# A change to a kernel

A Trainium2 kernel in Tile. Each change is traced through the code before it is run; then its result is given, and at the end why.

## The inputs

From the reference program:

~~~python
D_MODEL = 1024
BATCH = 1
SEQ = 256
DEPTH = 2
D_NSA = 512
D_LRU = 512
D_CONV = 512
D_MIX = D_NSA + D_LRU + D_CONV
HEAD_DIM = 64
N_HEADS = D_NSA // HEAD_DIM
N_KV = 2
N_REP = N_HEADS // N_KV
KV_W = N_KV * HEAD_DIM
L_CMP = 32
S_CMP = 16
CMP_HIDDEN = 256
L_SLC = 64
K_SEL = 16
WINDOW = 512
Q_BLOCK = 128
N_BRANCH = 3
ROPE_THETA = 10000.0
LRU_BLOCKS = 8
LRU_BLOCK_W = D_LRU // LRU_BLOCKS
LRU_CONV = 4
LRU_C = 8.0
CONV_K = 31
EPS = 1e-6
NEG = -1e30
FORCE = 1e4
COL_SIZES = (D_NSA, KV_W, KV_W, KV_W, KV_W, KV_W, KV_W, N_HEADS * N_BRANCH,
             D_NSA, D_LRU, D_LRU, D_CONV, D_CONV, D_CONV)
N_IN = D_NSA * 2 + KV_W * 6 + N_HEADS * N_BRANCH + D_LRU * 2 + D_CONV * 3
DEPTH_2 = 1
GRID_W = 64
CTX_LEN = 256
N_MOD = 6
MLA_HEADS = 4
MLA_Q_RANK = 256
MLA_KV_RANK = 128
MLA_NOPE = 128
MLA_ROPE = 64
MLA_V = 128
MLA_QK = MLA_NOPE + MLA_ROPE
ROPE_AXIS = MLA_ROPE // 2
ROPE_BASE = 10000.0
ML_HEADS = 4
ML_QK = 64
ML_V = 128
ML_CHUNK = 64
CONV_W = 3
PEER_HEADS = 8
def setup_inputs(seed=0):
    out = dict(first_inputs(seed))
    for name, value in second_inputs(seed + 1).items():
        if name != "x":
            out[name + "_2"] = value
    return out
def setup_inputs(seed=0):
    import zlib
    import numpy as np
    out = dict(_drawn_inputs(seed))
    spreads = {}
    factors = {'norm_g': 3.872,
     'b_gate': 8.0,
     'cmp_pos': 8.0,
     'lru_b_a': 8.0,
     'lru_b_i': 8.0,
     'conv_dw_b': 3.957,
     'conv_ln_g': 6.725,
     'conv_ln_b': 7.409,
     'final_g': 2.676,
     'b_ada_2': 5.685,
     'g_norm1_2': 8.0,
     'g_cq_2': 8.0,
     'g_ckv_2': 8.0,
     'g_qn_2': 8.0,
     'g_kn_2': 8.0,
     'b_igate_2': 64.0,
     'g_mlstm_2': 64.0,
     'g_norm2_2': 29.051}
    for name, (base, spread) in spreads.items():
        noise = np.random.default_rng([zlib.crc32(name.encode()), seed]).standard_normal(out[name].shape)
        drawn = base * np.exp(spread * noise) if base else spread * noise
        out[name] = __import__('jax').numpy.asarray(drawn.astype(out[name].dtype))
    for name, factor in factors.items():
        out[name] = (out[name] * factor).astype(out[name].dtype)
    return out
~~~

## The kernel

This version passes the check below. Parts that the changes do not touch are left out, as marked.

~~~python
import numpy as np
import concourse.bacc as bacc
import concourse.bass as bass
import concourse.tile as tile
from concourse import mybir
from concourse.bass_utils import run_bass_kernel_spmd
F32 = mybir.dt.float32
F32R = mybir.dt.float32r
BF = mybir.dt.bfloat16
F16 = mybir.dt.float16
I32 = mybir.dt.int32
U32 = mybir.dt.uint32
AF = mybir.ActivationFunctionType
ALU = mybir.AluOpType
AX = mybir.AxisListType
PSUM = bass.MemoryType.PSUM
T = 256
D = 1024
EPS = 1e-6
NEG = -1e30
MAGIC = 1597463007.0
QC, KCC, VCC, KSC, VSC, KWC, VWC, GC, ZNC, UC, ZLC, GAC, GBC, ZCC = (
# ... lines 23 to 37 left out
CN = {}
_o = 0
for _n, _w in (("ident", 128), ("ones", 128), ("cmask", 128), ("rmask", 128), ("perm1", 128), ("perm2", 128),
               ("ltri", 128), ("utri", 128), ("iota", 128), ("cos2", 256), ("sin2", 256), ("bd4", 4),
               ("id32", 32), ("cmpm", 32), ("cmpv", 2), ("invf", 1), ("sel0", 1), ("sel1", 1), ("half", 2)):
    CN[_n] = (_o, _o + _w)
    _o += _w
NCN = _o
def _ktile(w, n):
    k, m = w.shape
    return w.reshape(k // 128, 128, m // n, n).transpose(2, 1, 0, 3)
def _pk(w):
    return w.reshape(w.shape[0] // 128, 128, w.shape[1]).transpose(1, 0, 2)
def _vec(v):
    return v.reshape(-1, 128).T
def constants():
    c = np.zeros((128, NCN), np.float32)
    def put(name, v):
        a, b = CN[name]
        c[:, a:b] = v
    p = np.arange(128)
    put("ident", np.eye(128))
    put("ones", 1.0)
    put("cmask", np.where(p[None, :] > p[:, None], NEG, 0.0))
    put("rmask", np.where(p[None, :] < p[:, None], NEG, 0.0))
    def perm(blk):
        m = np.zeros((128, 128))
        half = blk // 2
        for b in range(0, 128, blk):
            for i in range(half):
                m[b + half + i, b + i] = -1.0
                m[b + i, b + half + i] = 1.0
        return m
# ... lines 71 to 88 left out
        tt = b * 128 + p
# ... lines 90 to 96 left out
HP = [g * 4 + j for j in range(4) for g in range(2)]
def pack(inp):
# ... lines 99 to 137 left out
    def put(l, name, v):
        a, b = PB1[name]
        pb[l, :, a:b] = v
# ... lines 141 to 154 left out
    def put2(name, v):
        a, b = PB2[name]
        pb2[:, a:b] = v
# ... lines 158 to 161 left out
    put2("gckv", _vec(f["g_ckv_2"][0]))
    for nm, src in (("gq", "g_qn_2"), ("gk", "g_kn_2")):
        g = f[src][0]
        put2(nm + "n", g[:128, None])
        put2(nm + "r", np.concatenate([g[128:], g[128:]])[:, None])
# ... lines 167 to 197 left out
P = dict(np=5, glu=14, kv=35, kk=40, q=41, cmp=46, cmpd=5, w1n=62, cv0=32, cvd=35, att=57, attd=5, mix=137, woa=131, ln=145, pw2=160, wob=138, mod=5, ll=25000, sl=6000, nm=3, mt=(62, 80, 170, 243, 270), sp=29, L0=10, L1=196, S=369, B=504, u0=10, cx=125, h1=2, h2=6, X=16, lri=37, lnk=7, tp=2, tq=0, ta=0, ml=40, mld=2.6, rt=36, g0=-32, ga=104, gb=161, gc=157)
ORDER = [",0,C1c,E2,,3s,B,,DF,Aw,x,,y,zp,q,,,", "C,0,c1,2F3w,,D,E,sB,,,,Ax,y,z,p,q,,"]
PATTERN = "mmcmcccmmmcccmmcmaaaa"
def program(tc, A, dbg=lambda *a: None, stop=99):
# ... lines 202 to 204 left out
    def at(us):
        tc.cur_priority = 1000 + int(us * 1000)
    def mk(p, shape, dt=F32, tag=None, bufs=None):
        cnt[0] += 1
        kw = {} if bufs is None else {"bufs": bufs}
        return p.tile(list(shape), dt, name=f"{tag}_{cnt[0]}", tag=tag, **kw)
    def mm(out, lhsT, rhs, start, stop):
        return pe.matmul(out, lhsT, rhs, start=start, stop=stop)
    def tr(out, in_, ident):
        pe.transpose(out, in_, ident)
    def stt(out, a, s, b, op0, op1, e=None):
        return (e or dve).scalar_tensor_tensor(out, a, s, b, op0=op0, op1=op1)
    def ts(out, a, s1, s2, op0, op1=ALU.bypass, e=None):
        return (e or dve).tensor_scalar(out, a, s1, s2, op0=op0, op1=op1)
    def tt(out, a, b, op, e=None):
        return (e or dve).tensor_tensor(out, a, b, op=op)
    mul, add, sub = ALU.mult, ALU.add, ALU.subtract
    at(0)
    cp = tc.alloc_tile_pool(name="cp", bufs=1)
    wp = tc.alloc_tile_pool(name="wp", bufs=1)
    XT = mk(cp, [128, 8, T], tag="XT")
# ... lines 226 to 229 left out
    def C(name):
        a, b = CN[name]
        return cst[:, a:b]
    ident, ones = C("ident"), C("ones")
# ... lines 234 to 239 left out
    def P1(l, name):
        a, b = PB1[name]
        return pb1[l][:, a:b]
    def P2(name):
        a, b = PB2[name]
        return pb2[:, a:b]
# ... lines 246 to 249 left out
    LOAD_LEAD, SPLIT_LEAD = P["ll"], P["sl"]
    NRAW, NSP, NWA, NWM = 5, 3, 2, 2
    def wload(src, shape, tag="w", bufs=NRAW, pl=wp):
        p = tc.cur_priority
        tc.cur_priority = max(p - LOAD_LEAD, 2000)
        w = mk(pl, shape, tag=tag, bufs=bufs)
        nc.sync.dma_start(w, src)
        tc.cur_priority = p
        return w
    def wsplit(src, shape, tag="w"):
        w = wload(src, shape, tag)
        p = tc.cur_priority
        tc.cur_priority = max(p - SPLIT_LEAD, 0)
        hi = mk(wp, shape, F32R, tag=tag + "h", bufs=NSP)
        act.activation(hi, w, AF.Copy)
        lo = mk(wp, shape, F32R, tag=tag + "l", bufs=NSP)
        if first_splits:
            with tc.issue_after(first_splits.pop()):
                ins = tt(lo, w, hi.bitcast(F32), sub)
        else:
            ins = tt(lo, w, hi.bitcast(F32), sub)
        tc.cur_priority = p
        if taps:
            behind(ins.ins, P["tp"] if p < 1000 * P["L1"] else P["tq"])
        return hi, lo
    first_splits = []
    taps = []
    def behind(ins, n):
        p = tc.cur_priority
        tc.cur_priority = p + 100000
        with tc.issue_after(ins):
            for _ in range(int(n)):
                if taps:
                    taps.pop(0)()
        tc.cur_priority = p
    def mm3(out, pairs, first=True, last=True, late=False):
        n = len(pairs)
        for i, (ah, al, bh, bl) in enumerate(pairs):
            mm(out, ah, bh, first and i == 0, False)
            if late:
                mm(out, al, bh, False, False)
            else:
                mm(out, ah, bl, False, False)
                mm(out, al, bh, False, last and i == n - 1)
        if late:
            for i, (ah, al, bh, bl) in enumerate(pairs):
                mm(out, ah, bl, False, last and i == n - 1)
    def rsqrt(p, v, shape, tag, bufs=2):
# ... lines 298 to 303 left out
        for _ in range(3):
# ... lines 305 to 312 left out
    ps = tc.alloc_tile_pool(name="ps", bufs=2, space=PSUM)
    PB = dict(acc=2, acx=1, s=2, t=1, o=1, c=1)
    turn = [0, 0]
    def psum(tag, shape):
        if tag == "acc":
            turn[1] = (turn[1] + 1) % 3
            tag = "acx" if turn[1] == 0 else "acc"
        return mk(ps, shape, tag=tag, bufs=PB[tag])
    def tpsum(shape):
        turn[0] ^= 1
        return psum("to"[turn[0]], shape)
# ... lines 324 to 326 left out
        acc = psum("s", [128, T])
# ... lines 328 to 343 left out
    def token_sums(p, srcs, scales=None):
        r, c = total(p, srcs, True, scales)
        acc = psum("s", [128, 2])
        for b in range(2):
            mm(acc[:, b:b + 1], r[:, b * 128:b * 128 + 128], ones[0:c, 0:1], True, True)
        return acc
    scaled = []
    def spread(p, y):
        bc = psum("t", [128, T])
        for b in range(2):
            dg = mk(p, [128, 128], tag="dg", bufs=2)
            ts(dg, ident, y[:, b:b + 1], None, mul)
            mm(bc[:, b * 128:b * 128 + 128], ones, dg, True, True)
        return bc
    def norm_rstd(p, srcs, dim, eps=EPS):
        return rstd(p, token_sums(p, srcs), dim, eps)
    def rstd(p, acc, dim, eps=EPS):
        v = mk(p, [128, 2], tag="nv", bufs=2)
        ts(v, acc, 1.0 / (32 * dim), eps, mul, add)
        return spread(p, rsqrt(p, v, [128, 2], "n"))
    hh = mk(cp, [128, 8, T], F32R, tag="hh")
    hl = mk(cp, [128, 8, T], F32R, tag="hl")
    def norm_apply(p, src, gain, shift=None, hi=None, lo=None, bc=None):
        if bc is None:
            bc = norm_rstd(p, [src[:, k] for k in range(8)], D)
# ... lines 369 to 391 left out
    b1 = tc.alloc_tile_pool(name="b1", bufs=1)
    lo64, hi64, full = slice(0, 64), slice(64, 128), slice(0, 128)
    def slot(tag, n, dt=F32, bufs=1):
        return mk(b1, [128, SLOTS[tag]], dt, tag=tag, bufs=bufs)[:, 0:n]
    SLOTS = dict(g1=2048, g2=2048, g3=2048, g4=2048, g5=2048, g6=2048, gz4=1024, cz=1024, lu=2180, cs=512, silc=258,
# ... lines 397 to 420 left out
    def tables():
# ... lines 422 to 427 left out
        BIG = 12582912.0
        HALFPI = 1.5707963267948966
        PI_IN = 3.1415925
# ... lines 431 to 448 left out
        act.activation(ab, ab, AF.Ln, bias=1.0)
# ... lines 450 to 465 left out
    def layer(l, L, hook=lambda n: None):
        at(L)
        last = norm_apply(b1, XT, P1(l, "ng"))
# ... lines 469 to 474 left out
        def proj2(i, t=None):
            acc = psum("acc", [128, 2, T])
            for q in range(2):
                if t is not None:
                    at(L + t + 2.6 * q)
                wh, wl = wsplit(A["w1"][l, i + q], [128, 8, 128])
                mm3(acc[:, q], [(wh[:, k], wl[:, k], hh[:, k], hl[:, k]) for k in range(8)], late=i == 0)
            if t is not None:
                at(L + t + 5.2)
            return acc
        def rope(acc, n, outs):
            u = mk(b1, [128, 2, T], tag="tmp2", bufs=2)
            act.activation(u[:, 0:n], acc[:, 0:n], AF.Copy)
            rot = psum("s", [128, 2, T])
            mm(rot[:, 0:n], C("perm1"), u[:, 0:n], True, True)
            t2 = mk(b1, [128, 2, T], tag="tmp2b", bufs=2)
            tt(t2[:, 0:n], rot[:, 0:n], sinT[:, None, :].broadcast_to([128, n, T]), mul)
            tt(u[:, 0:n], u[:, 0:n], cosT[:, None, :].broadcast_to([128, n, T]), mul)
            for dst, sl in outs:
                tt(dst, u[sl, 0:n], t2[sl, 0:n], add)
# ... lines 495 to 514 left out
        for a, src in ((0, kcr[:, 0]), (1, kv[:, 1])):
# ... lines 516 to 565 left out
        def lru_in(i, t):
            u = proj2(8 + i, t)
            act.activation(ul[:, i:i + 2, 3:], u, AF.Copy)
# ... lines 569 to 607 left out
        def lru_gates(i):
            act.activation(xc[:, i], ul[:, i, 0:T], AF.Identity, scale=lcw[:, i * 4:i * 4 + 1], bias=lcb[:, i:i + 1])
            for j in range(1, 4):
                stt(xc[:, i], ul[:, i, j:j + T], lcw[:, i * 4 + j:i * 4 + j + 1], xc[:, i], mul, add)
            rp = psum("s", [128, 2, T])
            for w in range(2):
                mm(rp[:, w], wai[:, w, i], xc[:, i], True, True)
            act.activation(tha[:, i], rp[:, 0], AF.Tanh, scale=0.5, bias=hba[l][:, i:i + 1])
            act.activation(thi[:, i], rp[:, 1], AF.Tanh, scale=0.5, bias=hbi[l][:, i:i + 1])
# ... lines 617 to 633 left out
        def zpair(i):
            acc = proj2(20 + i)
            th = mk(b1, [128, 2, T], tag="tmp2", bufs=2)
            act.activation(th, acc, AF.Tanh, scale=0.5)
            stt(gz[:, i:i + 2] if i < 8 else gzc[:, i - 8:i - 6], th, 1.0, acc, add, mul)
# ... lines 639 to 645 left out
            def weights(bi, hs):
                w = mk(b1, [128, 8], tag="gsb", bufs=3)[:, hs]
                dve.reciprocal(w, sums[:, bi, hs])
                tt(w, w, gate[b][:, bi, hs], mul)
                return w
# ... lines 651 to 714 left out
        def pick(i):
            return (hh, hl, i) if i < 8 else (mch, mcl, i - 8)
        def msplit(i, src):
            h, lo, j = pick(i)
            act.activation(h[:, j:j + 2], src, AF.Copy)
            tt(lo[:, j:j + 2], src, h[:, j:j + 2].bitcast(F32), sub)
# ... lines 721 to 739 left out
        def conv_proj(n, pw):
            acc = psum("acc", [128, 2, T])
            for q in range(2):
                for k in range(4):
                    mm(acc[:, q], pw[k // 2][:, k % 2, (n + q) * 128:(n + q + 1) * 128], cv[:, k], k == 0, k == 3)
            stt(gzc[:, n:n + 2], acc, 0.5, gzc[:, n:n + 2], mul, mul)
            msplit(8 + n, gzc[:, n:n + 2])
# ... lines 747 to 749 left out
        def load_pw():
            pw.extend(wload(A["pw2"][l, :, k:k + 2], [128, 2, 512], "wa", NWA, b1) for k in (0, 2))
# ... lines 752 to 794 left out
    modt = mk(cp, [128, 48, 2], tag="modt")
    sc0 = mk(cp, [128, 8], tag="sc0")
    mg = {}
# ... lines 798 to 801 left out
        def prep():
            nc.sync.dma_start(pb2, A["pb2"])
            cT = P2("c").rearrange("p (k w) -> p k w", w=2)
            pool.memset(sc, 0.0)
            s2 = sc[:, :, 0:2]
            act.activation(s2, cT, AF.Tanh, scale=0.5)
            stt(s2, s2, 1.0, cT, add, mul)
            ts(s2, s2, 0.5, None, mul)
            act.activation(sc0, sc[:, :, 0], AF.Copy)
# ... lines 811 to 833 left out
    def modsum(acc, m, k):
        w = wload(A["wada"][m, k], [128, 4, 256]).rearrange("p j c -> p (j c)")
        s = sc0[:, k:k + 1]
        if k == 0 and m != 5:
            ts(acc, w, s, None, mul)
        else:
            stt(acc, w, s, acc, mul, add)
# ... lines 841 to 856 left out
    def second(C0, S):
# ... lines 858 to 860 left out
        CX = slot("g1", 2048).rearrange("p (k t) -> p k t", k=8)
# ... lines 862 to 864 left out
        H = [(chh, chl), (hh, hl)]
# ... lines 866 to 874 left out
        def proj(w, tiles, t):
            acc = psum("acc", [128, 2, T])
            h, lo = H[w]
            for q, i in enumerate(tiles):
                at(t + 2.6 * q)
                wh, wl = wsplit(A["w2t"][i], [128, 8, 128])
                mm3(acc[:, q], [(wh[:, k], wl[:, k], h[:, k], lo[:, k]) for k in range(8)], late=w == 1 and i < 2)
            at(t + 2.6 * len(tiles))
            return acc
        def natural(name, w, t):
            accs = [psum("acc", [128, 512]) for _ in range(2)]
            h, lo = H[w]
            for i, k0 in enumerate(range(0, 8, 2)):
                at(t + 2.6 * i)
                wh, wl = wsplit(A[name][:, k0:k0 + 2], [128, 2, 512])
                for b in range(2):
                    bs = slice(b * 128, b * 128 + 128)
                    mm3(accs[b], [(h[:, k, bs], lo[:, k, bs], wh[:, k - k0], wl[:, k - k0]) for k in (k0, k0 + 1)],
                        k0 == 0, k0 == 6)
            return accs
        yield
        GT = mk(b1, [128, 4, 16], tag="GT")
# ... lines 897 to 907 left out
        def conv3(acc, i, outs):
            u = cu[ci[0] % 3]
            ci[0] += 1
            act.activation(u[:, 1:T + 1], acc, AF.Copy)
            y = mk(b1, [128, T], tag="tmp", bufs=3)
            act.activation(y, u[:, 0:T], AF.Copy, scale=cqk[:, 3 * i:3 * i + 1])
            for j in (1, 2):
                stt(y, u[:, j:j + T], cqk[:, 3 * i + j:3 * i + j + 1], y, mul, add)
            th = mk(b1, [128, T], tag="tmp", bufs=3)
            act.activation(th, y, AF.Tanh, scale=0.5)
            for dst, sl in outs:
                stt(dst, th[sl], 1.0, y[sl], add, mul)
        def gates(w, acc):
            gt = slot("hidr", T)[0:16]
            act.copy(gt, acc[64:80])
            gp = psum("t", [128, 2, 16])
            for b in range(2):
                tr(gp[:, b], gt[:, b * 128:b * 128 + 128], ident[0:16, 0:16])
            tt(GT[:, 2 * w:2 * w + 2], gp, bif[:, None, :].broadcast_to([128, 2, 16]), add)
        def kvr(w, t):
            acc = proj(w, (2, 7), t)
            act.activation(ckv[:, w], acc[:, 0], AF.Copy)
            gates(w, acc[:, 1])
            act.activation(skr[0:64, w], acc[0:64, 1], AF.Square)
            for sl in (lo64, hi64):
                act.activation(krr[sl, w], acc[0:64, 1], AF.Copy, scale=P2("gkr")[lo64])
        def keys(w, t):
            acc = proj(w, (5, 6), t)
            for r in range(2):
                conv3(acc[:, r], 2 + r, [(km[:, r, w], full)])
        def values(w, t):
            for b, acc in enumerate(natural("w2v", w, t)):
                act.activation(va[:, w * 2 + b, :, 0:128], acc.rearrange("p (h v) -> p h v", v=128), AF.Copy)
# ... lines 941 to 946 left out
        acc = psum("s", [128, T])
# ... lines 948 to 955 left out
        acc = psum("s", [128, 2, 2])
# ... lines 957 to 968 left out
        bc = spread(b1, y1)
# ... lines 970 to 979 left out
        X = S + P["X"]
# ... lines 981 to 983 left out
        def rope2(u, dst):
            rot = psum("s", [128, T])
            mm(rot, C("perm2"), u, True, True)
            t1 = mk(b1, [128, T], tag="tmp", bufs=3)
            tt(t1, u, C("cos2"), mul)
            t2 = mk(b1, [128, T], tag="tmp", bufs=3)
            tt(t2, rot, C("sin2"), mul)
            tt(dst, t1, t2, add)
# ... lines 992 to 996 left out
        act.activation(lf, lf, AF.Ln, bias=1.0)
# ... lines 998 to 1001 left out
        before = {0: (((1, 2, 3), (0, 1, 2)), ((2, 3), (0, 1)), ((3,), (0,))),
                  1: (((0, 2), (1, 3)), ((3,), (0,)), ((2, 3), (0, 1)), ((2,), (1,)))}
        def tiles(v, ix, dl):
            return v[:, ix[0]:ix[-1] + 1:(ix[1] - ix[0] if len(ix) > 1 else 1), dl]
# ... lines 1006 to 1047 left out
        bc = norm_rstd(b1, [cq[:, k] for k in range(2)], 256)
# ... lines 1049 to 1082 left out
        act.activation(u, accr, AF.Copy, scale=P2("gqr"))
# ... lines 1084 to 1111 left out
        for b, acc in enumerate(natural("w2o", 1, X + 31)):
# ... lines 1113 to 1130 left out
        for q in range(4):
            tr(rp[:, q * 128:q * 128 + 128], rk[:, q * 4:q * 4 + 4], ident)
        rkh, rkl = slot("blk", 512, F32R)[0:4], slot("cw2", 512, F32R)[0:4]
        act.activation(rkh, rp, AF.Copy)
        tt(rkl, rp, rkh.bitcast(F32), sub)
        for h in range(4):
            bc = psum("s", [128, 512])
            one = id8[0:4, h:h + 1].broadcast_to([4, 128])
            mm(bc, one, rkh, True, False)
            mm(bc, one, rkl, False, True)
            tt(kn[:, h], kn[:, h], bc, mul)
            hs = (lo64, hi64)[h % 2]
            tt(krz[hs, h], krf[hs], bc[hs], mul)
        pTs = slot("wa", 1024, bufs=NWA).rearrange("p (k t) -> p k t", k=4)
        def mla():
            for h in range(4):
                for b in range(2):
                    bs = slice(b * 128, b * 128 + 128)
                    s = psum("s", [128, 512])
                    mm(s, qn[:, h, bs], kn[:, h], True, False)
                    mm(s, qr[:, h // 2, bs], krz[:, h], False, True)
                    mx = mk(b1, [128, 2], tag="mmx", bufs=4)
                    dve.tensor_reduce(mx[:, 0:1], s, axis=AX.X, op=ALU.max)
                    rqc = rq[:, b * 4 + h:b * 4 + h + 1]
                    stt(mx[:, 1:2], mx[:, 0:1], -1.0, rqc, mul, mul)
                    pr = slot(("blk", "cw2")[b], 512)
                    sm = mk(b1, [128, 1], tag="msm", bufs=4)
                    act.activation(pr, s, AF.Exp, bias=mx[:, 1:2], scale=rqc, accum_out=sm)
                    dve.reciprocal(sm, sm)
                    ts(pr, pr, sm, None, mul)
                    pT = tpsum([128, 4, 128])
                    for kt in range(4):
                        tr(pT[:, kt], pr[:, kt * 128:(kt + 1) * 128], ident)
                    act.activation(pTs[:, :, bs], pT, AF.Copy)
                    yield
                o = psum("acc", [128, T])
                for kt in range(4):
                    mm(o, vml[:, kt, h * 128:(h + 1) * 128], pTs[:, kt], kt == 0, kt == 3)
                act.activation(chh[:, h], o, AF.Copy)
                tt(chl[:, h], o, chh[:, h].bitcast(F32), sub)
        hs = [slot(t, 512).rearrange("p (h v) -> p h v", h=4) for t in ("vsw", "kv")]
        def finish(r):
            ss = mk(b1, [128, 2, 2], tag="ss", bufs=2)
            for b in range(2):
                for e in range(2):
                    junk = mk(b1, [128, 128], tag="dg", bufs=2)
                    act.activation(junk, hs[b][:, 2 * r + e], AF.Square, accum_out=ss[:, b, e:e + 1])
            ss = ss.rearrange("p b e -> p (b e)")
            ts(ss, ss, 1.0 / 128, EPS, mul, add)
            y = rsqrt(b1, ss, [128, 4], "rl", 2)
            ts(y, y, 0.5, None, mul)
            rs = slice(2 * r, 2 * r + 2)
            for b in range(2):
                bs = slice(b * 128, b * 128 + 128)
                hv = hs[b][:, rs]
                tt(hv, hv, y[:, 2 * b:2 * b + 2, None].broadcast_to([128, 2, 128]), mul)
                hf = hv.rearrange("p h v -> p (h v)")
                tt(hf, hf, so[b][:, 256 * r:256 * r + 256], mul)
                tp = tpsum([128, 2, 128])
                for h in range(2):
                    tr(tp[:, h], hv[:, h], ident)
                act.activation(chh[:, 4 + 2 * r:6 + 2 * r, bs], tp, AF.Copy)
                tt(chl[:, 4 + 2 * r:6 + 2 * r, bs], tp, chh[:, 4 + 2 * r:6 + 2 * r, bs].bitcast(F32), sub)
        def cells():
            for r in range(2):
                qk = mk(cp, [128, 4, 2, T], tag=("hh", "hl")[r])
                for q in range(4):
                    acc = psum("acc", [128, 2, T])
# ... lines 1199 to 1201 left out
                for d in range(2):
                    W = []
                    g6 = slot("g6", 2048).rearrange("p (e q t c) -> p e q t c", e=2, q=4, t=2) if d else None
                    for e in range(2):
# ... lines 1206 to 1213 left out
                        E = g6[:, e] if d else slot("wm", 1024, bufs=NWM).rearrange("p (q t c) -> p q t c", q=4, t=2)
                        for q in range(2):
                            act.activation(E[:, q], mb[:, :, 0], AF.Exp, scale=-1.0, bias=av[:, q, dh:dh + 1])
                        if d == 0:
                            spec = ((2, slice(0, 2), m4[:, 1:3]), (3, slice(1, 2), m4[:, 3:4]))
                        else:
                            spec = ((2, slice(0, 1), m4[:, 1:2]), (3, slice(0, 2), m4[:, 0::3]))
                        for q, sl, src in spec:
                            act.activation(E[:, q, sl], src, AF.Exp, scale=-1.0, bias=av[:, q, dh:dh + 1])
                        q4 = qk[:, :, e].rearrange("p q (t c) -> p q t c", c=128)
                        tt(E[:, 0:2], E[:, 0:2], q4[:, 0:2], mul)
                        for q, sl, src in spec:
                            tt(E[:, q, sl], E[:, q, sl], q4[:, q, sl], mul)
                        W.append(E)
# ... lines 1228 to 1245 left out
                finish(r)
        gt1 = modt[:, 16:24, 0]
        def project(j):
            for n2 in range(4):
                wh, wl = wsplit(A["wo2"][j, n2], [128, 4, 256])
                acc = psum("acc", [128, 2, T])
                for q in range(2):
                    s = slice(q * 128, q * 128 + 128)
                    mm3(acc[:, q], [(wh[:, k, s], wl[:, k, s], chh[:, 4 * j + k], chl[:, 4 * j + k]) for k in range(4)])
                    n = n2 * 2 + q
                    stt(XT[:, n], acc[:, q], gt1[:, n:n + 1], XT[:, n], mul, add)
                yield
        steps = dict(m=mla(), c=cells(), a=project(0), x=modparts())
        n = 0
        for c in PATTERN:
# ... lines 1261 to 1263 left out
        for c in "mcxa":
            for _ in steps[c]:
                pass
        dbg("mix", chh.bitcast(F32))
        at(X + 93)
# ... lines 1269 to 1274 left out
        for q in range(2):
            for k in range(8):
                mm(bp[:, q:q + 1], w0[q][:, k], modt[:, 24 + k, 0:1], k == 0, k == 7)
        b0 = mk(b1, [128, 2], tag="nv4")
        act.activation(b0, bp, AF.Copy)
# ... lines 1280 to 1284 left out
        for q in range(2):
            act.activation(w0h[:, q], w0[q], AF.Copy)
            tt(w0l[:, q], w0[q], w0h[:, q].bitcast(F32), sub)
        xh = slot("g1", 2048, F32R).rearrange("p (k t) -> p k t", k=8)
        xl = slot("g5", 2048, F32R).rearrange("p (k t) -> p k t", k=8)
        at(X + 100)
        for n, _ in enumerate(project(1)):
            at(X + 101.5 + 2.6 * n)
            for k in (2 * n, 2 * n + 1):
                gk = mg["pr"][:, k:k + 1]
                act.activation(xh[:, k], XT[:, k], AF.Copy, scale=gk)
                stt(xl[:, k], XT[:, k], gk, xh[:, k].bitcast(F32), mul, sub)
            at(X + 100 + 2.6 * (n + 1))
        dbg("x2", XT)
        at(X + 111)
        ssum = token_sums(b1, [XT[:, k] for k in range(8)])
        v = mk(b1, [128, 2], tag="nv", bufs=2)
        ts(v, ssum, 1.0 / (32 * D), EPS, mul, add)
# ... lines 1303 to 1315 left out
        for b in range(2):
            for q in range(2):
                mm(sp[:, b, q], qs[:, q, b * 128:b * 128 + 128], sk0[:, q], True, True)
            stt(sca0[:, b], sp[:, b], y[:, b:b + 1], kb, mul, add)
        hh = mk(cp, [128, 8, T], F32R, tag="hh")
        hl = mk(cp, [128, 8, T], F32R, tag="hl")
        act.activation(rs2, y, AF.Copy)
        b1.release()
    def peer(B):
        pp = tc.alloc_tile_pool(name="pp", bufs=1, reuse_waits="tile")
        def pst(tag, shape):
            if tag == "v":
                turn[1] = (turn[1] + 1) % 4
                tag = ("acx", "c", "o", "t")[turn[1]]
            else:
                tag = dict(u="acc", g="s")[tag]
            return mk(ps, shape, tag=tag, bufs=PB[tag])
        at(B - 20)
        sk = mk(pp, [128, 16, 128], tag="sk")
        nc.sync.dma_start(sk, A["subk"])
        identr = mk(pp, [128, 128], F32R, tag="identr")
        act.activation(identr, ident, AF.Copy)
        hn = [mk(pp, [128, D], tag=f"hn{b}") for b in range(2)]
        eix = [mk(pp, [128, 8, 16], U32, tag=f"eix{b}") for b in range(2)]
        gat = [mk(pp, [128, 8, 16], tag=f"gat{b}") for b in range(2)]
        sca = mk(pp, [128, 7, 2, 2, 128], tag="sca")
        def scores(h, t):
            acc = pst("u", [128, 2, T])
            for q in range(2):
                at(t + 2.6 * q)
                wh, wl = wsplit(A["wpq"][2 * h + q], [128, 8, 128])
                mm3(acc[:, q], [(wh[:, k], wl[:, k], hh[:, k], hl[:, k]) for k in range(8)])
            at(t + 5.2)
            qs = mk(pp, [128, 2, T], tag="qs", bufs=2)
            act.activation(qs, acc, AF.Copy)
            sp = pst("g", [128, 2, 2, 128])
            for b in range(2):
                for q in range(2):
                    mm(sp[:, b, q], qs[:, q, b * 128:b * 128 + 128], sk[:, 2 * h + q], True, True)
            act.activation(sca[:, h - 1], sp, AF.Copy)
        def normed():
            bc = psum("t", [128, T])
            for b in range(2):
                dg = mk(pp, [128, 128], tag="dg", bufs=3)
                ts(dg, ident, rs2[:, b:b + 1], None, mul)
                mm(bc[:, b * 128:b * 128 + 128], ones, dg, True, True)
            t = mk(pp, [128, 2 * D], tag="G", bufs=NG).rearrange("p (k t) -> p k t", k=8)
            for k in range(8):
                stt(t[:, k], XT[:, k], mg["pr"][:, k:k + 1], bc, mul, mul)
                sh = modt[:, 24 + k, 0:1]
                act.activation(hh[:, k], t[:, k], AF.Identity, bias=sh)
            for k in range(8):
                stt(hl[:, k], t[:, k], modt[:, 24 + k, 0:1], hh[:, k].bitcast(F32), add, sub)
        def natural():
            for b in range(2):
                for d in range(2):
                    acc = pst("u", [128, 4, 128])
                    for k in range(4):
                        for i, x in enumerate((hh, hl)):
                            last = mm(acc[:, k], x[:, d * 4 + k, b * 128:b * 128 + 128], identr, i == 0, i == 1)
                    act.activation(hn[b][:, d * 512:d * 512 + 512], acc.rearrange("p a b -> p (a b)"), AF.Copy)
            return last
        def subscores(h, b, p):
            return sca0[:, b, p] if h == 0 else sca[:, h - 1, b, p]
        def decode(pos, si, n, c, out):
            pi = mk(pp, [128, 2, 16], U32, tag="pi", bufs=2)[:, :, 0:n]
            yield ts(pi[:, 0], pos, c.bit_length() - 1, None, ALU.logical_shift_right)
            yield ts(pi[:, 1], pos, c - 1, None, ALU.bitwise_and)
            pf = mk(pp, [128, 2, 16], tag="pf", bufs=2)[:, :, 0:n]
            yield dve.tensor_copy(pf, pi)
            sif = mk(pp, [128, 2, 16], tag="sif", bufs=2)[:, :, 0:c]
            yield dve.tensor_copy(sif, si[:, :, 0:c])
            oh = mk(pp, [128, 512], tag="oh", bufs=1)[:, 0:2 * n * c].rearrange("p (w k c) -> p w k c", w=2, k=n)
            io = C("iota")[:, None, 0:c].broadcast_to([128, n, c])
            if n == 16:
                yield tt(oh.rearrange("p w k c -> p (w k) c"), C("iota")[:, None, 0:c].broadcast_to([128, 2 * n, c]),
                         pf.rearrange("p w k -> p (w k)")[:, :, None].broadcast_to([128, 2 * n, c]), ALU.is_equal)
            else:
                for w in range(2):
                    yield tt(oh[:, w], io, pf[:, w, :, None].broadcast_to([128, n, c]), ALU.is_equal)
            for w in range(2):
                yield tt(oh[:, w], oh[:, w], sif[:, w, None, :].broadcast_to([128, n, c]), mul)
            ij = mk(pp, [128, 2, 16], tag="ij", bufs=2)[:, :, 0:n]
            if n == 16:
                yield dve.tensor_reduce(ij.rearrange("p w k -> p (w k)"), oh.rearrange("p w k c -> p (w k) c"),
                                        axis=AX.X, op=add)
            else:
                for w in range(2):
                    yield dve.tensor_reduce(ij[:, w], oh[:, w], axis=AX.X, op=add)
            yield stt(out, ij[:, 0], 128.0, ij[:, 1], mul, add)
        def routing(h, b):
            def top16(v, ix, src, n, part=(0, 1)):
                if 0 in part:
                    yield dve.max(v[:, 0:8], src)
                    yield dve.max_index(ix[:, 0:8], v[:, 0:8], src)
                if 1 in part:
                    w = mk(pp, [128, n], tag="tmp", bufs=2)
                    yield dve.match_replace(w, v[:, 0:8], src, -3e38)
                    yield dve.max(v[:, 8:16], w)
                    yield dve.max_index(ix[:, 8:16], v[:, 8:16], w)
            first = h == 0 and b == 0
            sv = mk(pp, [128, 2, 16], tag="sv", bufs=2)
            si = mk(pp, [128, 2, 16], U32, tag="si", bufs=2)
            best = mk(pp, [128, 16], tag="best", bufs=2)
            pos = mk(pp, [128, 16], U32, tag="pos", bufs=2)
            e = eix[b][:, h]
            for p in range(2):
                yield from top16(sv[:, p], si[:, p], subscores(h, b, p), 128, (0,) if first else (0, 1))
            if first:
                c8 = mk(pp, [128, 8, 8], tag="c8")
                yield tt(c8, sv[:, 0, 0:8, None].broadcast_to([128, 8, 8]),
                         sv[:, 1, None, 0:8].broadcast_to([128, 8, 8]), add)
                yield from top16(best, pos, c8.rearrange("p a b -> p (a b)"), 64, (0,))
                yield from decode(pos[:, 0:8], si, 8, 8, e[:, 0:8])
                yield None
                for p in range(2):
                    yield from top16(sv[:, p], si[:, p], subscores(h, b, p), 128, (1,))
            cand = mk(pp, [128, 16, 16], tag="cand", bufs=1)
            yield tt(cand, sv[:, 0, :, None].broadcast_to([128, 16, 16]),
                     sv[:, 1, None, :].broadcast_to([128, 16, 16]), add)
            yield from top16(best, pos, cand.rearrange("p a b -> p (a b)"), 256, (1,) if first else (0, 1))
            if first:
                yield from decode(pos[:, 8:16], si, 8, 16, e[:, 8:16])
            else:
                yield from decode(pos, si, 16, 16, e)
            g = gat[b][:, h]
            yield ts(g, best, best[:, 0:1], None, sub)
            sm = mk(pp, [128, 1], tag="sm", bufs=2)
            act.activation(g, g, AF.Exp, accum_out=sm)
            yield dve.reciprocal(sm, sm)
            yield ts(g, g, sm, None, mul)
        xn = XT.rearrange("p k t -> p (k t)").rearrange("p (b d) -> p b d", b=2)
        def residual(held):
            xp = [pst("v", [128, 4, 128]) for _ in range(4)]
            for b in range(2):
                for k in range(8):
                    with tc.issue_after(held.ins):
                        tr(xp[b * 2 + k // 4][:, k % 4], XT[:, k, b * 128:b * 128 + 128], ident)
            for i in range(4):
                act.activation(xn[:, i // 2, (i % 2) * 512:(i % 2) * 512 + 512],
                               xp[i].rearrange("p a b -> p (a b)"), AF.Copy)
        vacc = []
        side = []
        def experts(h, b, t, nside, chunks):
            if not vacc:
                vacc.extend(pst("v", [128, 512]) for _ in range(4))
            c = 0
            for n in chunks:
                s = mk(pp, [128, 4], tag="s", bufs=3)
                rows = []
                for j in range(n):
                    k = c + j
                    at(t + PICK * k)
                    G = mk(pp, [128, 2 * D], tag="G", bufs=NG)
                    pool.indirect_dma_start(out=G, out_offset=None, in_=A["uv"],
                                            in_offset=bass.IndirectOffsetOnAxis(ap=eix[b][:, h, k:k + 1], axis=0))
                    at(t + PICK * k + 6)
                    with tc.issue_after(placed.ins):
                        dot = dve.scalar_tensor_tensor(G[:, 0:D], G[:, 0:D], 1.0, hn[b], op0=mul, op1=mul,
                                                       accum_out=s[:, j:j + 1])
                    rows.append(G)
                    if j == n - 1:
                        act.activation(s[:, 0:n], s[:, 0:n], AF.Gelu)
                        w = mk(pp, [128, 4], tag="w4", bufs=3)
                        tt(w[:, 0:n], s[:, 0:n], gat[b][:, h, c:c + n], mul)
                    with tc.issue_after(dot.ins):
                        for _ in range(nside):
                            while side and next(side[0], 0) == 0:
                                side.pop(0)
                for j, G in enumerate(rows):
                    dg = mk(pp, [128, 128], tag="dg", bufs=3)
                    act.activation(dg, ident, AF.Copy, scale=w[:, j:j + 1])
                    for d in range(2):
                        mm(vacc[b * 2 + d], dg, G[:, D + d * 512:D + d * 512 + 512], h == 0 and c + j == 0,
                           h == 7 and c + j == 15)
                c += n
        PICK, NG = 2.5, 9
        U0 = B + P["u0"]
        at(B)
        fast = routing(0, 0)
        for ins in fast:
            if ins is None:
                break
            found = ins
        at(B + 2)
        with tc.issue_after(found.ins):
            normed()
        at(B + 7)
        with tc.issue_after(found.ins):
            for ins in fast:
                placed = ins
        at(B + 8)
        held = natural()
        first_splits.extend([found.ins] * 2)
        scores(1, B + 9)
        at(B + 16)
        residual(held)
        gtb = mk(pp, [128, 2, 512], tag="gtb")
        gs = mk(pp, [128, D], tag="gs")
        at(B + 10)
        pool.memset(gs, 0.0)
        nc.sync.dma_start(gs[0:1], A["bgate"])
        def gate_sums():
            for k in range(8):
                modsum(gs, 5, k)
                yield 1
            for hf in range(2):
                gp = pst("g", [128, 512])
                mm(gp, ones, gs[:, hf * 512:hf * 512 + 512], True, True)
                act.activation(gtb[:, hf], gp, AF.Copy)
        def finish(b):
            fin = mk(pp, [128, 2 * D], tag="G", bufs=NG)
            for d in range(2):
                o = fin[:, d * 512:d * 512 + 512]
                tt(o, vacc[b * 2 + d], gtb[:, d], mul)
                yield 1
                tt(o, o, xn[:, b, d * 512:d * 512 + 512], add)
                nc.sync.dma_start(A["out"][b * 128:b * 128 + 128, d * 512:d * 512 + 512], o)
                yield 1
        for r in range(16):
            nxt = [routing(q % 8, q // 8) for q in ((1, 2) if r == 0 else (r + 2,)) if q < 16]
            side[0:0] = nxt
            if r == 3:
                side.append(gate_sums())
            if r == 10:
                side.append(finish(0))
            if r < 6:
                scores(r + 2, U0 + 16 * PICK * r - 12)
            experts(r % 8, r // 8, U0 + 16 * PICK * r, 4 if r == 0 else 2, (4, 4, 4, 4) if r < 15 else (4, 4, 4, 2, 1, 1))
            at(U0 + 16 * PICK * (r + 1))
            while side and (side[0] in nxt or r in (6, 12)):
                for _ in side.pop(0):
                    pass
        at(U0 + 16 * PICK * 16 + 20)
        for _ in finish(1):
            pass
        pp.release()
    steps = modulation()
    at(P["mod"])
    steps.pop(0)()
    def hook(n, l):
        if n == 0:
            if l == 1:
                next(two)
            return
        for i in range(min(int(P["nm"]), len(steps)) if l == 0 else len(steps)):
            at(P["mt"][int(P["np"]) - len(steps)])
            steps.pop(0)()
    layer(0, P["L0"], lambda n: hook(n, 0))
    two = second(P["L1"] + P["cx"], P["S"])
    layer(1, P["L1"], lambda n: hook(n, 1))
    for _ in two:
        pass
    peer(P["B"])
    ps.release()
    wp.release()
    cp.release()
def kernel(**inputs):
    packed = pack(inputs)
    nc = bacc.Bacc("TRN2", target_bir_lowering=False, num_devices=1)
    A = {k: nc.dram_tensor(k, v.shape, mybir.dt.from_np(v.dtype), kind="ExternalInput").ap() for k, v in packed.items()}
    A["out"] = nc.dram_tensor("out", (T, D), F32, kind="ExternalOutput").ap()
    with tile.TileContext(nc, schedule_with_timeline_sim=True) as tc:
        program(tc, A)
    r = run_bass_kernel_spmd(nc, [packed], core_ids=[0])
    return np.asarray(r.results[0]["out"]).reshape(1, T, D)
~~~

## The check

Each version is built for the chip and then run in the instruction-level simulator with its race detector on. The run must end, and the outputs must be finite and agree with the reference within bounds. A version can fail by a data race, a semaphore race, a deadlock, NaN or inf, wrong values, a read of memory that it has not written, or a refusal by the build. The simulator fills memory that was never written with NaN and refuses most reads of bytes that still belong to an earlier tile. Tile gives a tile its slot at its first write; tiles of one tag take their slots in the order in which the code first writes them, while other ready work may be reordered; a deadlock over slots is found when the kernel is built.

## Change 1, to the kernel above

~~~diff
--- before.py
+++ after.py
@@ -1,3 +1,4 @@
+from contextlib import nullcontext
 import numpy as np
 import concourse.bacc as bacc
 import concourse.bass as bass
@@ -1339,12 +1340,13 @@
         eix = [mk(pp, [128, 8, 16], U32, tag=f"eix{b}") for b in range(2)]
         gat = [mk(pp, [128, 8, 16], tag=f"gat{b}") for b in range(2)]
         sca = mk(pp, [128, 7, 2, 2, 128], tag="sca")
-        def scores(h, t):
+        def scores(h, t, held=None):
             acc = pst("u", [128, 2, T])
             for q in range(2):
                 at(t + 2.6 * q)
                 wh, wl = wsplit(A["wpq"][2 * h + q], [128, 8, 128])
-                mm3(acc[:, q], [(wh[:, k], wl[:, k], hh[:, k], hl[:, k]) for k in range(8)])
+                with tc.issue_after(held.ins) if held else nullcontext():
+                    mm3(acc[:, q], [(wh[:, k], wl[:, k], hh[:, k], hl[:, k]) for k in range(8)])
             at(t + 5.2)
             qs = mk(pp, [128, 2, T], tag="qs", bufs=2)
             act.activation(qs, acc, AF.Copy)
@@ -1359,22 +1361,28 @@
                 dg = mk(pp, [128, 128], tag="dg", bufs=3)
                 ts(dg, ident, rs2[:, b:b + 1], None, mul)
                 mm(bc[:, b * 128:b * 128 + 128], ones, dg, True, True)
-            t = mk(pp, [128, 2 * D], tag="G", bufs=NG).rearrange("p (k t) -> p k t", k=8)
+            t = [mk(wp, [128, 4, 256], tag="w", bufs=NRAW) for _ in range(2)]
             for k in range(8):
-                stt(t[:, k], XT[:, k], mg["pr"][:, k:k + 1], bc, mul, mul)
-                sh = modt[:, 24 + k, 0:1]
-                act.activation(hh[:, k], t[:, k], AF.Identity, bias=sh)
-            for k in range(8):
-                stt(hl[:, k], t[:, k], modt[:, 24 + k, 0:1], hh[:, k].bitcast(F32), add, sub)
-        def natural():
-            for b in range(2):
-                for d in range(2):
-                    acc = pst("u", [128, 4, 128])
-                    for k in range(4):
+                o = t[k // 4][:, k % 4]
+                stt(o, XT[:, k], mg["pr"][:, k:k + 1], bc, mul, mul)
+                act.activation(o, o, AF.Identity, bias=modt[:, 24 + k, 0:1])
+            return t
+        def halves(t):
+            for k in range(0, 8, 2):
+                src = t[k // 4][:, k % 4:k % 4 + 2]
+                act.activation(hh[:, k:k + 2], src, AF.Copy)
+                tt(hl[:, k:k + 2], src, hh[:, k:k + 2].bitcast(F32), sub)
+        def natural(b, t=None):
+            bs = slice(b * 128, b * 128 + 128)
+            for d in range(2):
+                acc = pst("u", [128, 4, 128])
+                for k in range(4):
+                    if t is None:
                         for i, x in enumerate((hh, hl)):
-                            last = mm(acc[:, k], x[:, d * 4 + k, b * 128:b * 128 + 128], identr, i == 0, i == 1)
-                    act.activation(hn[b][:, d * 512:d * 512 + 512], acc.rearrange("p a b -> p (a b)"), AF.Copy)
-            return last
+                            mm(acc[:, k], x[:, d * 4 + k, bs], identr, i == 0, i == 1)
+                    else:
+                        tr(acc[:, k], t[d][:, k, bs], ident)
+                act.activation(hn[b][:, d * 512:d * 512 + 512], acc.rearrange("p a b -> p (a b)"), AF.Copy)
         def subscores(h, b, p):
             return sca0[:, b, p] if h == 0 else sca[:, h - 1, b, p]
         def decode(pos, si, n, c, out):
@@ -1444,16 +1452,13 @@
             act.activation(g, g, AF.Exp, accum_out=sm)
             yield dve.reciprocal(sm, sm)
             yield ts(g, g, sm, None, mul)
-        xn = XT.rearrange("p k t -> p (k t)").rearrange("p (b d) -> p b d", b=2)
-        def residual(held):
-            xp = [pst("v", [128, 4, 128]) for _ in range(4)]
-            for b in range(2):
-                for k in range(8):
-                    with tc.issue_after(held.ins):
-                        tr(xp[b * 2 + k // 4][:, k % 4], XT[:, k, b * 128:b * 128 + 128], ident)
-            for i in range(4):
-                act.activation(xn[:, i // 2, (i % 2) * 512:(i % 2) * 512 + 512],
-                               xp[i].rearrange("p a b -> p (a b)"), AF.Copy)
+        def residual(b):
+            for d in range(2):
+                xp = pst("u", [128, 4, 128])
+                cells = XT[:, 4 * d:4 * d + 4, b * 128:b * 128 + 128]
+                for k in range(4):
+                    tr(xp[:, k], cells[:, k], ident)
+                act.activation(cells, xp, AF.Copy)
         vacc = []
         side = []
         def experts(h, b, t, nside, chunks):
@@ -1479,15 +1484,24 @@
                         w = mk(pp, [128, 4], tag="w4", bufs=3)
                         tt(w[:, 0:n], s[:, 0:n], gat[b][:, h, c:c + n], mul)
                     with tc.issue_after(dot.ins):
-                        for _ in range(nside):
+                        for _ in range(nside if h or b or c else 0):
                             while side and next(side[0], 0) == 0:
                                 side.pop(0)
+                if h == 0 and b == 0 and c == 0:
+                    at(t + 6)
+                    with tc.issue_after(dot.ins):
+                        halves(tokens)
+                    first_splits.extend([dot.ins] * 2)
                 for j, G in enumerate(rows):
                     dg = mk(pp, [128, 128], tag="dg", bufs=3)
                     act.activation(dg, ident, AF.Copy, scale=w[:, j:j + 1])
                     for d in range(2):
-                        mm(vacc[b * 2 + d], dg, G[:, D + d * 512:D + d * 512 + 512], h == 0 and c + j == 0,
-                           h == 7 and c + j == 15)
+                        last = mm(vacc[b * 2 + d], dg, G[:, D + d * 512:D + d * 512 + 512], h == 0 and c + j == 0,
+                                  h == 7 and c + j == 15)
+                if h == 0 and b == 0 and c == 0:
+                    scores(1, t + 8, last)
+                if h == 0 and b == 0 and c == 4:
+                    scores(2, t + 20)
                 c += n
         PICK, NG = 2.5, 9
         U0 = B + P["u0"]
@@ -1499,17 +1513,13 @@
             found = ins
         at(B + 2)
         with tc.issue_after(found.ins):
-            normed()
-        at(B + 7)
+            tokens = normed()
+        at(B + 3)
         with tc.issue_after(found.ins):
             for ins in fast:
                 placed = ins
-        at(B + 8)
-        held = natural()
-        first_splits.extend([found.ins] * 2)
-        scores(1, B + 9)
-        at(B + 16)
-        residual(held)
+        at(B + 4)
+        natural(0, tokens)
         gtb = mk(pp, [128, 2, 512], tag="gtb")
         gs = mk(pp, [128, D], tag="gs")
         at(B + 10)
@@ -1529,21 +1539,36 @@
                 o = fin[:, d * 512:d * 512 + 512]
                 tt(o, vacc[b * 2 + d], gtb[:, d], mul)
                 yield 1
-                tt(o, o, xn[:, b, d * 512:d * 512 + 512], add)
+                o4 = o.rearrange("p (k n) -> p k n", k=4)
+                tt(o4, o4, XT[:, 4 * d:4 * d + 4, b * 128:b * 128 + 128], add)
                 nc.sync.dma_start(A["out"][b * 128:b * 128 + 128, d * 512:d * 512 + 512], o)
                 yield 1
+        route = {}
         for r in range(16):
-            nxt = [routing(q % 8, q // 8) for q in ((1, 2) if r == 0 else (r + 2,)) if q < 16]
-            side[0:0] = nxt
             if r == 3:
                 side.append(gate_sums())
             if r == 10:
                 side.append(finish(0))
-            if r < 6:
-                scores(r + 2, U0 + 16 * PICK * r - 12)
-            experts(r % 8, r // 8, U0 + 16 * PICK * r, 4 if r == 0 else 2, (4, 4, 4, 4) if r < 15 else (4, 4, 4, 2, 1, 1))
-            at(U0 + 16 * PICK * (r + 1))
-            while side and (side[0] in nxt or r in (6, 12)):
+            for q in (1, 2) if r == 0 else (r + 2,):
+                if q < 16:
+                    route[q] = routing(q % 8, q // 8)
+            side[0:0] = [route[q] for q in (r + 1, r + 2) if q in route]
+            t = U0 + 16 * PICK * r
+            if r in (2, 4):
+                at(t)
+                residual(r // 2 - 1)
+            if r == 3:
+                at(t)
+                natural(1)
+            if 0 < r < 6:
+                scores(r + 2, t - 12)
+            experts(r % 8, r // 8, t, 4 if r == 0 else 3 if r == 1 else 2, (2, 2, 4, 4, 4) if r == 0 else (4, 4, 4, 4) if r < 15 else (4, 4, 4, 2, 1, 1))
+            at(t + 16 * PICK)
+            ahead = route.pop(r + 1, None)
+            for _ in ahead or ():
+                pass
+            side[:] = [x for x in side if x is not ahead and x not in route.values()]
+            while side and r in (6, 12):
                 for _ in side.pop(0):
                     pass
         at(U0 + 16 * PICK * 16 + 20)
~~~

### Trace

1. Hunks, in diff order.
- Import of `nullcontext`.
- `scores` gains `held`, an issue edge on its `mm3` matmuls.
- `normed` writes two tiles of tag "w" (`wp`, bufs 5) in place of a "G" tile and returns them. New `halves` writes `hh`/`hl`. `natural(b, t)` handles one block, with "acc" PSUM tiles and an fp32 `tr` path.
- `residual(b)` transposes cells of `XT` in place through "acc"; `xn` is removed.
- `experts`: no side steps in the first chunk, then `halves`, `first_splits`, `scores(1)`, and `scores(2)` at `c == 4`.
- Prologue: `natural(0, tokens)`; early `scores(1)` and `residual` removed.
- `finish` reads `XT` cells.
- Round loop: `route` dict, `residual` at r = 2, 4, `natural(1)` at r = 3, chunks (2,2,4,4,4) at r = 0, new draining.

2. Is `normed` the same value? `stt(o, XT[:, k], ..., bc, mul, mul)` then Identity with `bias=modt[:, 24 + k, 0:1]` gives o = t + shift. `halves` gives hh = copy(o) and hl = o − hh. The old code had hh = t + shift and hl = (t + shift) − hh, the same pair. With T = 256, `t[k // 4][:, k % 4]` is [128, 256]. For k = 0, 2, 4, 6, `src` is t[0][0:2], t[0][2:4], t[1][0:2], t[1][2:4], which covers all eight k.

3. `natural(0, tokens)`: `tr(acc[:, k], t[d][:, k, 0:128], ident)` puts feature block 4d+k at columns d·512 + k·128 of `hn[0]`, the old layout. `acc` is 2 KiB, one bank. The Trainium skill, PSUM — Partial Sum Buffer, states that four transposes packed into one bank are fine because nothing accumulates. `hn[0]` is written before the first dot. `hn[1]` is written at r = 3 from `hh`/`hl` (written at r = 0) and first read at r = 8.

4. Do the "w" slots deadlock? Order of first writes: t0, t1, four tiles of `scores(1)` and `scores(2)`, then later ones, five slots. t0 and t1 are released after the transposes and `halves`. The `tt` of `halves` queue behind `dot.ins` of chunk 0, which needs `hn[0]`, the gather, `eix` and `placed`, and none of these needs a "w" tile later than t0 and t1. The split's `tt(lo, ...)` also issues after `dot.ins` and needs "wl" slots (3), freed by earlier matmuls. At worst the fourth score tile waits for t0's or the first score tile's release, and both come. The first write of t0 needs a slot from the loads of `second`, whose readers precede it in code and do not depend on `peer`. No cycle forms.

5. "acc" tiles (bufs 2): natural d0, d1, `scores(1)`, `scores(2)`, and so on; each is freed by its `act` copy. `scores(1)` matmuls issue after `last` of chunk 0, which needs `dg`, `w`, `gat[0][:, 0]` and `vacc`. `gat` is written by `fast`, drained in the prologue. `vacc` takes "acx", "c", "o", "t". Tag "t" has one buffer, held by `bc`, whose last reader is the `stt` for k = 7 in `normed`. It is released independently of `vacc`. Removing four `pst("v")` calls shifts `turn[1]` by 4, which mod 4 is no change.

6. Round 0: is `sca` written before the routing reads it? side = [route1, route2]. Chunks start at c = 0, 2, 4, 8, 12.
- c = 0: `nside if h or b or c else 0` gives 0 steps, and `scores(1)` is then traced, writing `sca[:, 0]`.
- Steps: c = 2 gives 2·4 = 8, c = 4 gives 16, for 24 before `scores(2)`.
- Yields of a non-first routing: 2×5 top16, 1 cand, 5 top16, decode 2+1+1+1+2+1+1 = 9, then 3, for 28 in all.
- 24 < 28, so route2 (reading `sca[:, 1]`) has not started when `scores(2)` is traced.
- c = 8, 12 add 32 steps, 56 in all. Step 29 pops route1 and runs route2's first yield, so route2 completes 28 yields.
The earlier read that was suspected does not occur.

7. Later rounds. The end of r = 0 pops route1 (exhausted) and strips route2 from side.
- r = 1: side = [route2, route3]; `scores(3, t - 12)` is traced before `experts`, writing `sca[:, 2]`. 48 steps finish route3. route2 is drained before r = 2 uses `eix[0][:, 2]`.
- r = 5: `scores(7)` writes `sca[:, 6]`, the last index of 7, before route7.
- r = 6: route8 is (h 0, b 1) and reads `sca0`.
- r = 14: side = [route15]; it is drained for r = 15.
Each route q is drained at the end of round q−1, and routes run one after another, so the bufs=1 tags "cand" and "oh" never have two users at once.

8. Side jobs. `gate_sums` is appended at r = 3 and survives the filter. With 32 steps and 28 yields per round, 4 steps are spare: r = 3 takes k 0–3, r = 4 takes k 4–7, and r = 5 runs the tail that writes `gtb`, with r = 6 draining anyway. `finish(0)` is appended at r = 10; the 4 spare steps run its 4 yields. `vacc[0:2]` closes at r = 7 (`h == 7 and c + j == 15`). The chunks of r = 0 sum to 16, and the start flag is at c + j = 0. `fin` takes a "G" slot in mid-chunk. The chunk's 4 rows plus `fin` need 5 of the 9 slots.

9. `residual(b)`: `cells` is [128, 4, 128], strided along the free dimension only. All four transposes read `cells[:, k]` into `xp`. The copy depends on `xp`, so it overwrites `cells` only after those reads. Afterwards `XT[p, 4d+k, b·128+j]` holds token b·128+p, feature (4d+k)·128+j. `finish` reads `o4[p, k, n]` as feature d·512+k·128+n, the same index. `r // 2 - 1` gives b = 0 at r = 2 and b = 1 at r = 4. The cells of the two blocks are disjoint, and both are written before `finish(0)` at r = 10. `normed` reads the untransposed `XT` earlier in code, a write-after-read that Tile tracks. `modsum`, `scores` and `natural(1)` do not read `XT` in their printed lines.

10. Legality and space. The `act` copy reads PSUM and writes fp32 to SBUF. Both SBUF inputs of `tt(o4, ...)` and `tt(hl...)` start at partition 0. `hh` is produced as F32R by an activation, as `wsplit` does for matmul operands. Tile [128, 4, 256] is 4096 bytes, equal to [128, 8, 128], so tag "w" does not grow, and no PSUM tag is added. PE work on "acc" between `vacc` matmuls lands in other banks, so a start flag there does not clear `vacc`'s bits. `hh`/`hl` are allocated at the end of `second`; no printed line reads them before `halves`. The writers of `mg["pr"]` and `modt` are in lines left out, and these reads are unchanged.

11. Issue edges. `halves` and the first two splits queue behind the dot on VectorE, after `placed`. `normed` and the rest of `fast` queue behind `found`. Every edge points from earlier code to later code, so the edges alone close no loop. The dropped `held` edge only ordered the old `residual` transposes.

12. Weighing. No fault was found on the printed lines. The riskiest new access is route2's read of `sca[:, 1]`, with a margin of 24 against 28 steps. It is closed by `if h == 0 and b == 0 and c == 4: scores(2, t + 20)`, traced before route2 begins. Next in risk is slot pressure on tag "w", closed in step 4. The forecast is a pass.

Verdict before the run: it passes the check (chance of passing: 80 in 100).

### Result

The version passed the check.

## Why change 1 passed

A near version read memory that it had not written, or went out of bounds:

~~~text
RuntimeError: Attempt to read data for sbuf tensor sca_1240_7221 (id: 957) accessed memory that's potentially conflicting with
  - lu_1192_6923 (line 211, 
~~~

From that version to this one:

~~~diff
--- before.py
+++ after.py
@@ -1485,5 +1485,5 @@
                         tt(w[:, 0:n], s[:, 0:n], gat[b][:, h, c:c + n], mul)
                     with tc.issue_after(dot.ins):
-                        for _ in range(nside):
+                        for _ in range(nside if h or b or c else 0):
                             while side and next(side[0], 0) == 0:
                                 side.pop(0)
@@ -1501,4 +1501,6 @@
                 if h == 0 and b == 0 and c == 0:
                     scores(1, t + 8, last)
+                if h == 0 and b == 0 and c == 4:
+                    scores(2, t + 20)
                 c += n
         PICK, NG = 2.5, 9
@@ -1561,7 +1563,5 @@
             if 0 < r < 6:
                 scores(r + 2, t - 12)
-            experts(r % 8, r // 8, t, 3 if r < 2 else 2, (2, 2, 4, 4, 4) if r == 0 else (4, 4, 4, 4) if r < 15 else (4, 4, 4, 2, 1, 1))
-            if r == 0:
-                scores(2, t + 20)
+            experts(r % 8, r // 8, t, 4 if r == 0 else 3 if r == 1 else 2, (2, 2, 4, 4, 4) if r == 0 else (4, 4, 4, 4) if r < 15 else (4, 4, 4, 2, 1, 1))
             at(t + 16 * PICK)
             ahead = route.pop(r + 1, None)
~~~

The weak place is round 0. `side` starts as routings 1 and 2, which read `sca[:, h - 1, b, p]`, while `scores(1)` and `scores(2)` are now traced inside `experts`. The deciding rule comes from the code's trace order and the message: a read traced before its write is not held behind it and meets the earlier tile's bytes.

Two places keep the order. `range(nside if h or b or c else 0)` takes no step before `scores(1, t + 8, last)`. `if h == 0 and b == 0 and c == 4: scores(2, t + 20)` comes after 0 + 8 + 16 = 24 steps, and routing 2 starts at step 29, after routing 1's 28 yields.

The near version lacked both. With `range(nside)` and 3 steps, the first chunk ran 6 steps of routing 1, whose `dve.max` reads `sca[:, 0]` before any write to `sca`. It also traced `scores(2)` after all 48 steps, behind routing 2's read of `sca[:, 1]`. The message shows `sca_1240_7221` read over bytes of `lu_1192_6923`, a tag of the released pool `b1`. It names no slice; routing 1's read is likely the one. Each fault alone: not run. The kernel before the change traced both `scores` calls ahead of `experts`. The chip: not run.

The trace in hindsight. Step 6 decided it. Its counts hold on recount: 0, 8 and 16 steps make 24, against 10 + 1 + 5 + 9 + 3 = 28 yields. Step 12 ranked routing 2's read first; the near version likely failed earlier, on routing 1's read, which step 6 had closed with the zero-step line. Step 4 rested on unprinted readers of tag "w" in `second`. Step 10 rested on left-out writers of `mg["pr"]` and `modt`, and on `peer` seeing the new `hh` and `hl`. The pass settles these for the build and the simulator, along with the slot cycle on "w".

To carry over. When a producer such as `scores` moves inside a loop that also steps reader generators, count the steps taken before each producer call, from the first chunk on, and compare them with the yield at which each generator first reads that slice.
